# A change to a kernel

A Trainium2 kernel in Tile. Each change is traced through the code before it is run; then its result is given, and at the end why.

## The inputs

From the reference program:

~~~python
D_MODEL = 1024
BATCH = 1
SEQ = 1024
DEPTH = 2
HEAD_DIM = 64
N_MEM = 256
MEM_HEADS = 4
CROSS_WIDTH = MEM_HEADS * HEAD_DIM
MIX_WIDTH = 12 * HEAD_DIM
ATTN_WIDTH = MIX_WIDTH + CROSS_WIDTH
EPS = 1e-6
NEG = -1e30
MLA_HEADS = 12
MLA_Q_RANK = 384
MLA_KV_RANK = 256
MLA_NOPE = 64
MLA_ROPE = 32
MLA_V = 64
MLA_QK = MLA_NOPE + MLA_ROPE
ROPE_THETA = 10000.0
Q_BLOCK = 128
MLA_IN = MLA_Q_RANK + MLA_KV_RANK + MLA_ROPE + CROSS_WIDTH
SWA_Q_HEADS = 12
SWA_KV_HEADS = 4
SWA_GROUP = SWA_Q_HEADS // SWA_KV_HEADS
WINDOW = 128
SWA_IN = (SWA_Q_HEADS + 2 * SWA_KV_HEADS) * HEAD_DIM + CROSS_WIDTH
D_FF = 4 * D_MODEL
N_MLA_LAYERS = (DEPTH + 1) // 2
N_SWA_LAYERS = DEPTH // 2
kernel_name = "hybrid_mla_swa_sink_memx_sqrelu"
_drawn_inputs = setup_inputs
def setup_inputs(seed: int = 0) -> dict:
    key = jax.random.key(seed)
    ks = jax.random.split(key, 20)
    def w(k, shape, fan_in):
        return jax.random.normal(k, shape, jnp.float32) * (fan_in ** -0.5)
    def gain(k, shape):
        return 1.0 + 0.02 * jax.random.normal(k, shape, jnp.float32)
    x = jax.random.normal(ks[0], (BATCH, SEQ, D_MODEL), jnp.float32)
    mem = jax.random.normal(ks[1], (BATCH, N_MEM, D_MODEL), jnp.float32)
    offsets = jax.random.randint(ks[2], (BATCH, 1), 0, 1024, dtype=jnp.int32)
    positions = (offsets + jnp.arange(SEQ, dtype=jnp.int32)[None, :]).astype(jnp.int32)
    return {
        "x": x,
        "mem": mem,
        "positions": positions,
        "attn_norm_g": gain(ks[3], (DEPTH, D_MODEL)),
        "mlp_norm_g": gain(ks[4], (DEPTH, D_MODEL)),
        "mem_norm_g": gain(ks[5], (D_MODEL,)),
        "final_norm_g": gain(ks[6], (D_MODEL,)),
        "mla_w_in": w(ks[7], (N_MLA_LAYERS, D_MODEL, MLA_IN), D_MODEL),
        "mla_q_norm_g": gain(ks[8], (N_MLA_LAYERS, MLA_Q_RANK)),
        "mla_kv_norm_g": gain(ks[9], (N_MLA_LAYERS, MLA_KV_RANK)),
        "mla_w_uq": w(ks[10], (N_MLA_LAYERS, MLA_Q_RANK, MLA_HEADS * MLA_QK), MLA_Q_RANK),
        "mla_w_ukv": w(ks[11], (N_MLA_LAYERS, MLA_KV_RANK, MLA_HEADS * (MLA_NOPE + MLA_V)), MLA_KV_RANK),
        "swa_w_in": w(ks[12], (N_SWA_LAYERS, D_MODEL, SWA_IN), D_MODEL),
        "swa_sinks": 0.5 * jax.random.normal(ks[13], (N_SWA_LAYERS, SWA_Q_HEADS), jnp.float32),
        "w_mem_kv": w(ks[14], (DEPTH, D_MODEL, 2 * CROSS_WIDTH), D_MODEL),
        "w_o": w(ks[15], (DEPTH, ATTN_WIDTH, D_MODEL), ATTN_WIDTH),
        "mlp_w_up": w(ks[16], (DEPTH, D_MODEL, D_FF), D_MODEL),
        "mlp_w_down": w(ks[17], (DEPTH, D_FF, D_MODEL), D_FF),
    }
def setup_inputs(seed=0):
    import zlib
    import numpy as np
    out = dict(_drawn_inputs(seed))
    spreads = {}
    factors = {'attn_norm_g': 8.0,
     'mem_norm_g': 8.0,
     'final_norm_g': 20.532,
     'mla_q_norm_g': 8.0,
     'mla_kv_norm_g': 8.0,
     'swa_sinks': 161.588}
    for name, (base, spread) in spreads.items():
        noise = np.random.default_rng([zlib.crc32(name.encode()), seed]).standard_normal(out[name].shape)
        drawn = base * np.exp(spread * noise) if base else spread * noise
        out[name] = __import__('jax').numpy.asarray(drawn.astype(out[name].dtype))
    for name, factor in factors.items():
        out[name] = (out[name] * factor).astype(out[name].dtype)
    return out
~~~

## The kernel

This version passes the check below. Parts that the changes do not touch are left out, as marked.

~~~python
from contextlib import ExitStack
import numpy as np
import concourse.bass as bass
import concourse.tile as tile
from concourse import mybir
from concourse._compat import with_exitstack
F32 = mybir.dt.float32
F32R = mybir.dt.float32r
BF16 = mybir.dt.bfloat16
I32 = mybir.dt.int32
AF = mybir.ActivationFunctionType
ALU = mybir.AluOpType
AX = mybir.AxisListType.X
PSUM = bass.MemoryType.PSUM
DRAM = bass.MemoryType.DRAM
P = 128
D = 1024
S = 1024
NT = S // P
KT = D // P
FF = 4096
H = 12
EPS = 1e-6
NEG = -1e30
FAR = 1e33
QR, KVR, ROPE = 384, 256, 32
MLA_IN = 928
SWA_IN = 1536
MAGIC = 12582912.0
TWO_PI = 2.0 * np.pi
INV = [float(v) for v in (np.float32(10000.0) ** (-(np.arange(16, dtype=np.float32) * np.float32(2.0)) / np.float32(32.0))).astype(np.float32)]
SLOPES = [float(v) for v in (np.float32(2.0) ** (np.float32(-8.0) * (np.arange(12, dtype=np.float32) + np.float32(1.0)) / np.float32(12.0))).astype(np.float32)]
def parts(v, bits, n):
    out = []
    for _ in range(n):
        if v == 0.0:
            out.append(0.0)
            continue
        e = np.floor(np.log2(abs(v)))
        g = 2.0 ** (e - bits + 1)
        p = float(np.round(v / g) * g)
        out.append(p)
        v -= p
    return out
# ... lines 45 to 52 left out
):
# ... lines 54 to 57 left out
    def pool(name, side="left", space=None, bufs=1):
        kw = {"reuse_waits": "tile"}
        if space is not None:
            kw["space"] = space
        return tc.alloc_tile_pool(name=name, bufs=bufs, side=side, **kw)
    const = pool("const")
    ps_pool = pool("psum", space=PSUM)
    dram = ctx.enter_context(tc.tile_pool(name="dram", bufs=1, space=DRAM))
    def ps2(name):
        return ps_pool.tile([P, 1024], F32, tag="s", bufs=2, name=name)
    def ps1(name):
        return ps_pool.tile([P, 512], F32, tag="m", bufs=4, name=name)
    def f32(ap):
        return ap.bitcast(F32)
    def split(src, hi, lo, scale=None, lo_eng=None):
        if scale is None:
            nc.scalar.activation(hi, src, AF.Copy)
            (lo_eng or nc.vector).tensor_tensor(lo, src, f32(hi), ALU.subtract)
        else:
            nc.scalar.activation(hi, src, AF.Copy, scale=scale)
            nc.vector.scalar_tensor_tensor(lo, src, scale, f32(hi), ALU.mult, ALU.subtract)
    def mm3(ps, terms, first=True, last=True):
        n = len(terms)
        for i, (ah, al, bh, bl) in enumerate(terms):
            nc.tensor.matmul(ps, ah, bh, start=first and i == 0, stop=False)
            nc.tensor.matmul(ps, ah, bl, start=False, stop=False)
            nc.tensor.matmul(ps, al, bh, start=False, stop=last and i == n - 1)
    def mm3w(pss, terms):
        n = len(terms)
        for i, (ah, al, bs) in enumerate(terms):
            for ps, (bh, bl) in zip(pss, bs):
                nc.tensor.matmul(ps, ah, bh, start=i == 0, stop=False)
                nc.tensor.matmul(ps, ah, bl, start=False, stop=False)
            for ps, (bh, bl) in zip(pss, bs):
                nc.tensor.matmul(ps, al, bh, start=False, stop=i == n - 1)
    ident = const.tile([P, P], F32, name="ident")
    nc.gpsimd.memset(ident, 1.0)
    nc.gpsimd.affine_select(out=ident, in_=ident, compare_op=ALU.is_equal, fill=0.0, base=0, pattern=[[-1, P]], channel_multiplier=1)
    dmask = const.tile([P, P], F32, name="dmask")
    nc.gpsimd.memset(dmask, 0.0)
    nc.gpsimd.affine_select(out=dmask, in_=dmask, compare_op=ALU.is_ge, fill=NEG, base=0, pattern=[[-1, P]], channel_multiplier=1)
    eps_t = const.tile([P, 1], F32, name="eps_t")
    nc.gpsimd.memset(eps_t, EPS)
    sinks_b = const.tile([P, H], F32, name="sinks_b")
    nc.gpsimd.dma_start(out=sinks_b, in_=swa_sinks.partition_broadcast(P).rearrange("p o h -> p (o h)"))
    pos_i = const.tile([P, NT], I32, name="pos_i")
    with nc.allow_non_contiguous_dma(reason="positions, one per partition"):
        nc.gpsimd.dma_start(out=pos_i, in_=positions.rearrange("o (t p) -> p (o t)", p=P))
    def gain_b(pl, src, n, name):
        t = pl.tile([P, n], F32, name=name)
        nc.gpsimd.dma_start(out=t, in_=src.partition_broadcast(P))
        return t
    def gain_p(src, n, name):
        t = const.tile([P, n // P], F32, name=name)
        with nc.allow_non_contiguous_dma(reason="gains, one per partition"):
            nc.gpsimd.dma_start(out=t, in_=src.rearrange("(k p) -> p k", p=P))
        return t
# ... lines 115 to 120 left out
    def rstd_of(pl, src_parts, junk):
        k = len(src_parts)
        small_ct[0] += 1
        ss = pl.tile([P, 2], F32, tag="ss", bufs=4, name=f"ss{small_ct[0]}")
        rs = pl.tile([P, 2], F32, tag="rs", bufs=4, name=f"rs{small_ct[0]}")
        z = pl.tile([P, 2], F32, tag="zs", bufs=4, name=f"zs{small_ct[0]}")
# ... lines 127 to 137 left out
    def norm_y(pl, xt, name, bufs=2):
        y = pl.tile([P, D], F32, tag="y", bufs=bufs, name=f"y_{name}")
        rs = rstd_of(pl, [(xt, D)], y)
        nc.vector.tensor_scalar(y, xt, rs[:, 0:1], None, ALU.mult)
        return y
    def T_split(y, hi, lo, name):
        for a in range(0, KT, 4):
            ps = ps1(f"psT_{name}_{a}")
            for i in range(4):
                nc.tensor.transpose(ps[:, i * P : (i + 1) * P], y[:, (a + i) * P : (a + i + 1) * P], ident)
            split(ps.rearrange("p (k c) -> p k c", k=4), hi[:, a : a + 4], lo[:, a : a + 4])
    cosb = const.tile([P, NT, 16], F32, name="cosb")
    sinb = const.tile([P, NT, 16], F32, name="sinb")
    def rope_tables():
        tp = pool("ropet")
        V = nc.vector
        n = [0]
        def tmp():
            n[0] += 1
            return tp.tile([P, NT * 16], F32, name=f"rt{n[0]}")
        def rnd(src, mul):
            r = tmp()
            V.tensor_scalar(r, src, mul, MAGIC, ALU.mult, ALU.add)
            V.tensor_scalar(r, r, -MAGIC, None, ALU.add)
            return r
        def less(acc, k, c):
            V.scalar_tensor_tensor(acc, k, -c, acc, ALU.mult, ALU.add)
        def reduced(src):
            r = tmp()
            V.tensor_copy(r, src)
            k = rnd(src, 1.0 / TWO_PI)
            for c in parts(TWO_PI, 11, 4):
                less(r, k, c)
            return r
        def reduced_prod(h, c):
            k = rnd(h, c / TWO_PI)
            acc = tmp()
            V.memset(acc, 0.0)
            for pc, qc in zip(parts(c, 12, 4), parts(TWO_PI, 12, 4)):
                V.scalar_tensor_tensor(acc, h, pc, acc, ALU.mult, ALU.add)
                less(acc, k, qc)
            return acc
        posf = tp.tile([P, NT], F32, name="posf")
# ... lines 181 to 200 left out
        nc.scalar.activation(hs, th, AF.Sin, scale=0.5)
# ... lines 202 to 205 left out
    def rope(pl, src, dst, t, nh):
# ... lines 207 to 209 left out
        a = pl.tile([P, nh, 16], F32, tag="ra", bufs=2, name=f"ra{rope_ct[0]}")
        b = pl.tile([P, nh, 16], F32, tag="rb", bufs=2, name=f"rb{rope_ct[0]}")
        x1, x2 = src[:, :, 0:16], src[:, :, 16:32]
        V = nc.vector
# ... lines 214 to 221 left out
    def mem_kv(layer, kv, memT_h, memT_l, pl, wtag_bufs=3):
        wh = [pl.tile([P, KT, 256], F32R, name=f"wmh{layer}_{i}", tag=f"wmh{i}") for i in range(2)]
        wl = [pl.tile([P, KT, 256], F32R, name=f"wml{layer}_{i}", tag=f"wml{i}") for i in range(2)]
        for kt in range(KT):
            for i in range(2):
                raw = pl.tile([P, 256], F32, tag="wraw", bufs=wtag_bufs, name=f"wmr{layer}_{kt}_{i}")
# ... lines 228 to 236 left out
        for t in range(2):
# ... lines 238 to 240 left out
            split(pv, kv.v[:, t, :, 0:64], kv.v[:, t, :, 64:128])
    def dup_split(ps, kh, kl):
        nc.scalar.activation(kh[0:64], ps, AF.Copy)
        nc.scalar.activation(kh[64:128], ps, AF.Copy)
        nc.vector.tensor_tensor(kl[0:64], ps, f32(kh[0:64]), ALU.subtract)
        nc.vector.tensor_tensor(kl[64:128], ps, f32(kh[64:128]), ALU.subtract)
    def stack_split(ps, qs, scale):
        nc.scalar.activation(qs[0:64], ps, AF.Copy, scale=scale)
        nc.vector.scalar_tensor_tensor(qs[64:128], ps, scale, f32(qs[0:64]), ALU.mult, ALU.subtract)
    def add_halves(pl, ps, dst, n, name):
        tmp = pl.tile([64, 512], F32, tag="oh", bufs=2, name=f"oh_{name}")
        nc.scalar.activation(tmp[:, :n], ps[64:128, :n], AF.Copy)
        return tmp
    def pv_mm(po, terms):
        last = len(terms) - 1
        if not last:
            v_, ph, pl_, _ = terms[0]
            nc.tensor.matmul(po[0:64], v_[:, 0:64], ph, start=True, stop=False)
            nc.tensor.matmul(po[0:64], v_[:, 64:128], ph, start=False, stop=False)
            nc.tensor.matmul(po[0:64], v_[:, 0:64], pl_, start=False, stop=True)
            return
        for i, (v_, ph, pl_, c0) in enumerate(terms):
            if i:
                nc.tensor.matmul(po[0:64, c0:], v_[:, 0:64], pl_[:, c0:], start=False, stop=False)
            nc.tensor.matmul(po[:, c0:], v_, ph[:, c0:], start=i == 0, stop=i == last)
            if i == 0:
                nc.tensor.matmul(po[0:64], v_[:, 0:64], pl_, start=False, stop=False)
    def cross(layer, kv, qc, oc, pl):
        pv_, pT = {}, {}
        def c_qk(n):
            nm = f"{layer}_{n}"
            ps = ps2(f"pscx{nm}")
            for h in range(4):
                o = ps[:, h * 256 : (h + 1) * 256]
                q = qc[:, h, n * P : (n + 1) * P]
                nc.tensor.matmul(o, q, kv.kh[:, h, :], start=True, stop=False)
                nc.tensor.matmul(o, q, kv.kl[:, h, :], start=False, stop=True)
            pv_[n] = softmax4(pl, ps, nm)
        def c_T(n):
            g, b = n // 2, n % 2
            if b == 0:
                pT[g] = [pl.tile([P, 4, 2, 256], F32R, tag=f"cp{e}", bufs=1, name=f"cp{e}{layer}_{g}") for e in "hl"]
            p = pv_.pop(n)
            for j in range(2):
                pt = ps1(f"pscT{layer}_{n}_{j}")
                for i in range(4):
                    nc.tensor.transpose(pt[:, i * P : (i + 1) * P], p[:, j * 512 + i * P : j * 512 + (i + 1) * P], ident)
                for e in range(2):
                    o = [t[:, 2 * j + e, :, b * P : (b + 1) * P] for t in pT[g]]
                    split(pt[:, e * 256 : (e + 1) * 256].rearrange("p (k c) -> p k c", k=2), o[0], o[1])
        def c_pv(g):
            th, tl = pT.pop(g)
            for h in range(4):
                po = ps1(f"psco{layer}_{g}_{h}")[:, :256]
                pv_mm(po, [(kv.v[:, k, h, :], th[:, h, k, :], tl[:, h, k, :], 0) for k in range(2)])
                tmp = add_halves(pl, po, None, 256, f"c{layer}_{g}_{h}")
                r = slice((h % 2) * 64, (h % 2) * 64 + 64)
                nc.vector.tensor_tensor(oc[r, h // 2, g * 256 : (g + 1) * 256], po[0:64, :], tmp[:, :256], ALU.add)
# ... lines 299 to 305 left out
    def softmax4(pl, ps, nm):
        p = pl.tile([P, 1024], F32, tag="cp", bufs=2, name=f"cp{nm}")
        st = pl.tile([P, 12], F32, tag="cst", bufs=4, name=f"cst{nm}")
        nmx, sm, rc = st[:, 0:4], st[:, 4:8], st[:, 8:12]
        nc.vector.reduce_max(nmx, ps.rearrange("p (h k) -> p h k", h=4), axis=AX, negate=True)
        for h in range(4):
            nc.scalar.activation(p[:, h * 256 : (h + 1) * 256], ps[:, h * 256 : (h + 1) * 256], AF.Exp, bias=nmx[:, h : h + 1], accum_out=sm[:, h : h + 1])
        nc.vector.reciprocal(rc, sm)
        for h in range(4):
            nc.vector.tensor_scalar(p[:, h * 256 : (h + 1) * 256], p[:, h * 256 : (h + 1) * 256], rc[:, h : h + 1], None, ALU.mult)
        return p
    def mem_T(pl):
        mh = pl.tile([P, KT, 256], F32R, name="memTh")
        ml = pl.tile([P, KT, 256], F32R, name="memTl")
        for t in range(2):
            xt = pl.tile([P, D], F32, tag="xt", bufs=2, name=f"mem{t}")
            nc.sync.dma_start(out=xt, in_=mem[t * P : (t + 1) * P, :])
            y = norm_y(pl, xt, f"mem{t}")
            T_split(y, mh[:, :, t * P : (t + 1) * P], ml[:, :, t * P : (t + 1) * P], f"mem{t}")
        return mh, ml
    def kv_tiles(pl, layer):
        kv = MemKV()
        kv.kh = pl.tile([P, 4, 256], F32R, name=f"kmh{layer}")
        kv.kl = pl.tile([P, 4, 256], F32R, name=f"kml{layer}")
        kv.v = pl.tile([P, 2, 4, 128], F32R, name=f"vm{layer}")
        return kv
    ocp = pool("ocp")
    oc = ocp.tile([P, 2, S], F32, name="oc")
    xq = pool("xq")
    qc = xq.tile([P, 4, S], F32R, name="qc0")
    kv0 = kv_tiles(xq, 0)
    cp = pool("cp", "right")
    cTh = cp.tile([P, 5, S], F32R, name="cTh")
    cTl = cp.tile([P, 5, S], F32R, name="cTl")
    krT = cp.tile([32, S], F32, name="krT")
    pa = pool("pa")
    xts = []
    def load_x(t):
        xt = pa.tile([P, D], F32, tag="xt", bufs=2, name=f"x0_{t}")
        nc.sync.dma_start(out=xt, in_=x[t * P : (t + 1) * P, :])
        return xt
    xts = [load_x(0), load_x(1)]
    wih = pa.tile([P, KT, MLA_IN], F32R, name="wih")
    wil = pa.tile([P, KT, MLA_IN], F32R, name="wil")
    for kt in range(KT):
        raw = pa.tile([P, MLA_IN], F32, tag="wraw", bufs=2, name=f"wir{kt}")
# ... lines 352 to 354 left out
    CQC, CKR = 640, 896
    xT, cs_ = {}, {}
    def a_T(t):
        y = norm_y(pa, xts[t], f"a{t}")
        xh = pa.tile([P, KT, P], F32R, tag="xh", bufs=2, name=f"xh{t}")
        xl = pa.tile([P, KT, P], F32R, tag="xl", bufs=2, name=f"xl{t}")
        T_split(y, xh, xl, f"a{t}")
        if t + 2 < NT:
            xts.append(load_x(t + 2))
        xT[t] = (xh, xl)
    def a_in(t):
        xh, xl = xT.pop(t)
        ps = ps2(f"psin{t}")
        mm3w([ps[:, 0:512], ps[:, 512:MLA_IN]],
             [(xh[:, kt, :], xl[:, kt, :], [(wih[:, kt, 0:512], wil[:, kt, 0:512]), (wih[:, kt, 512:MLA_IN], wil[:, kt, 512:MLA_IN])]) for kt in range(KT)])
        c = pa.tile([P, MLA_IN], F32, tag="c", bufs=2, name=f"c{t}")
        rs = rstd_of(pa, [(ps[:, 0:QR], QR), (ps[:, QR : QR + KVR], KVR)], c)
        nc.vector.tensor_scalar(c[:, 0:QR], ps[:, 0:QR], rs[:, 0:1], None, ALU.mult)
        nc.vector.tensor_scalar(c[:, QR : QR + KVR], ps[:, QR : QR + KVR], rs[:, 1:2], None, ALU.mult)
        nc.scalar.activation(c[:, CQC : CQC + 256], ps[:, 672:928], AF.Copy, scale=0.125)
        rope(pa, ps[:, 640:672].rearrange("p (h c) -> p h c", h=1), c[:, CKR : CKR + 32].rearrange("p (h c) -> p h c", h=1), t, 1)
        cs_[t] = c
# ... lines 377 to 379 left out
        pt = [ps1(f"psct{t}_{i}") for i in range(2)]
# ... lines 381 to 383 left out
        pv = [q.rearrange("p (k c) -> p k c", k=4) for q in pt]
# ... lines 385 to 403 left out
    kv_d = [dram.tile([P, 1024], F32, name=f"kvd{i}") for i in range(3)]
# ... lines 405 to 409 left out
    qn = qnp.tile([P, 6, S], F32, name="qn")
    kvp = pool("kvp")
    kn = kvp.tile([P, 6, S], F32, name="kn")
    v = kvp.tile([P, NT, H * 64], F32, name="v")
    qr = kvp.tile([P, 3, S], F32, name="qr")
    krs = kvp.tile([32, S], F32, name="krs")
    nc.vector.tensor_copy(krs, krT)
    wu = pool("wu", "right")
    def wpair(k, n, name):
        return [wu.tile([P, k, n], F32R, name=f"{name}{e}") for e in "hl"]
    wqn, wqr, wkn, wkv = wpair(3, 768, "wqn"), wpair(3, 384, "wqr"), wpair(2, 768, "wkn"), wpair(2, 768, "wkv")
    def split_cols(raw, dst, kt, h0, nh, c0, w, g):
        o = [d[:, kt, h0 * w : (h0 + nh) * w].rearrange("p (h c) -> p h c", c=w) for d in dst]
        split(raw[:, :, c0 : c0 + w], o[0], o[1], scale=g[:, kt : kt + 1])
    for kt in range(2):
        for i in range(2):
            raw = wu.tile([P, 6, 128], F32, tag="wraw", bufs=2, name=f"wkr{kt}_{i}")
# ... lines 427 to 429 left out
    for kt in range(3):
        for i in range(2):
            raw = wu.tile([P, 6, 96], F32, tag="wraw", bufs=2, name=f"wqr{kt}_{i}")
# ... lines 433 to 437 left out
        ps = ps2(f"pskn{j}")
# ... lines 439 to 441 left out
        ps = ps2(f"psqn{j}")
# ... lines 443 to 445 left out
    for t in range(NT):
        sl = slice(t * P, (t + 1) * P)
        ps = ps2(f"psv{t}")
# ... lines 449 to 453 left out
        qt = wu.tile([P, 384], F32, tag="qt", bufs=2, name=f"qt{t}")
        rope(wu, pq.rearrange("p (h c) -> p h c", h=H), qt.rearrange("p (h c) -> p h c", h=H), t, H)
        pt = ps1(f"psqt{t}")[:, 0:384]
# ... lines 457 to 461 left out
    at = pool("at", "right")
    SC = float(np.float32(96.0 ** -0.5))
    def head_tiles(h):
        r = slice((h % 2) * 64, (h % 2) * 64 + 64)
        q32 = at.tile([96, S], F32, tag="q32", bufs=1, name=f"q32_{h}")
        k32 = at.tile([96, S], F32, tag="k32", bufs=1, name=f"k32_{h}")
        nc.sync.dma_start(out=q32[0:64], in_=qn[r, h // 2, :])
        nc.sync.dma_start(out=q32[64:96], in_=qr[(h % 4) * 32 : (h % 4) * 32 + 32, h // 4, :])
        nc.sync.dma_start(out=k32[0:64], in_=kn[r, h // 2, :])
        nc.sync.dma_start(out=k32[64:96], in_=krs)
        qh = at.tile([96, S], F32R, tag="qh", bufs=2, name=f"qh{h}")
        ql = at.tile([96, S], F32R, tag="ql", bufs=2, name=f"ql{h}")
        kh = at.tile([96, S], F32R, tag="kh", bufs=2, name=f"kh{h}")
        kl = at.tile([96, S], F32R, tag="kl", bufs=2, name=f"kl{h}")
        vv = at.tile([P, NT, 128], F32R, tag="vv", bufs=2, name=f"vv{h}")
        split(q32, qh, ql, lo_eng=nc.gpsimd)
        split(k32, kh, kl, lo_eng=nc.gpsimd)
        split(v[:, :, h * 64 : (h + 1) * 64], vv[:, :, 0:64], vv[:, :, 64:128], lo_eng=nc.gpsimd)
        return qh, ql, kh, kl, vv
    def qk(h, tl, i):
        qh, ql, kh, kl, _ = tl
        n = (i + 1) * P
        ps = ps2(f"pss{h}_{i}")
        qs = slice(i * P, (i + 1) * P)
        segs = [(a, min(a + 512, n)) for a in range(0, n, 512)]
        for (qq, kk, st) in ((qh, kh, 0), (qh, kl, 1), (ql, kh, 2)):
            for a, b in segs:
                nc.tensor.matmul(ps[:, a:b], qq[:, qs], kk[:, a:b], start=st == 0, stop=st == 2)
        nc.vector.tensor_tensor(ps[:, n - P : n], ps[:, n - P : n], dmask, ALU.add)
        st = at.tile([P, 4], F32, tag="st", bufs=6, name=f"st{h}_{i}")
        nc.vector.reduce_max(st[:, 0:1], ps[:, :n], axis=AX, negate=True)
        nc.vector.tensor_scalar(st[:, 1:2], st[:, 0:1], SC, None, ALU.mult)
        p = at.tile([P, S], F32, tag="p", bufs=3, name=f"p{h}_{i}")
        nc.scalar.activation(p[:, :n], ps[:, :n], AF.Exp, bias=st[:, 1:2], scale=SC, accum_out=st[:, 2:3])
        nc.vector.reciprocal(st[:, 3:4], st[:, 2:3])
        nc.vector.tensor_scalar(p[:, :n], p[:, :n], st[:, 3:4], None, ALU.mult)
        return p
    def pT_of(h, i, p, pth, ptl):
        n = i + 1
        b = (i % 2) * P
        for a in range(0, n, 4):
            w = min(4, n - a)
            pt = ps1(f"pspt{h}_{i}_{a}")
            for k in range(w):
                nc.tensor.transpose(pt[:, k * P : (k + 1) * P], p[:, (a + k) * P : (a + k + 1) * P], ident)
            split(pt[:, : w * P].rearrange("p (k c) -> p k c", k=w), pth[:, a : a + w, b : b + P], ptl[:, a : a + w, b : b + P])
    def pv(h, g, vv, pth, ptl):
        po = ps1(f"pso{h}_{g}")[:, 0:256]
        n = 2 * g + 2
        order = [0, 1] if g == 0 else [0, n - 1] + list(range(1, n - 1))
        pv_mm(po, [(vv[:, k, :], pth[:, k, :], ptl[:, k, :], P if k == n - 1 and g else 0) for k in order])
        tmp = add_halves(at, po, None, 256, f"m{h}_{g}")
        r = slice((h % 2) * 64, (h % 2) * 64 + 64)
        nc.vector.tensor_tensor(qn[r, h // 2, g * 256 : (g + 1) * 256], po[0:64, :], tmp[:, :256], ALU.add)
    units = [(h, g) for h in range(H) for g in range(4)]
    tiles = {0: head_tiles(0)}
    back = []
    for (h, g) in units:
        if g == 2 and h + 1 < H:
            tiles[h + 1] = head_tiles(h + 1)
        ps_ = [qk(h, tiles[h], 2 * g + b) for b in range(2)]
        if back:
            pv(*back.pop())
        pth = at.tile([P, NT, 256], F32R, tag="pth", bufs=2, name=f"pth{h}_{g}")
        ptl = at.tile([P, NT, 256], F32R, tag="ptl", bufs=2, name=f"ptl{h}_{g}")
        if g == 0:
            nc.gpsimd.memset(f32(pth[:, 1, 0:P]), 0.0)
            nc.gpsimd.memset(f32(ptl[:, 1, 0:P]), 0.0)
        for b in range(2):
            pT_of(h, 2 * g + b, ps_[b], pth, ptl)
        back.append((h, g, tiles[h][4], pth, ptl))
    pv(*back.pop())
    at.release()
    kvp.release()
    x1 = dram.tile([S, D], F32, name="x1")
    def wo_phase(layer, x_src, o_at, xt, xnh, xnl, wd, side):
# ... lines 538 to 540 left out
        def prep(half):
            r = []
            for j in range(4):
                raw = wd.raw.tile([P, 2, 512], F32, tag="raw", bufs=2, name=f"wor{layer}_{half}_{j}")
                nc.sync.dma_start(out=raw, in_=w_o[layer].rearrange("(k p) n -> p k n", p=P)[:, 2 * j : 2 * j + 2, half * 512 : half * 512 + 512])
                wh = wd.d.tile([P, 2, 512], F32R, tag="dh", bufs=4, name=f"woh{layer}_{half}_{j}")
                wl = wd.d.tile([P, 2, 512], F32R, tag="dl", bufs=4, name=f"wol{layer}_{half}_{j}")
                split(raw, wh, wl)
                r += [(wh[:, i, :], wl[:, i, :]) for i in range(2)]
            return r
        for half in range(2):
# ... lines 552 to 554 left out
            def o_split(t):
                r = []
                for k0 in (0, 4):
                    oh = pe.tile([P, 4, P], F32R, tag="oh4", bufs=3, name=f"oh{layer}_{half}_{t}_{k0}")
                    ol = pe.tile([P, 4, P], F32R, tag="ol4", bufs=3, name=f"ol{layer}_{half}_{t}_{k0}")
                    for src, a, b in o_at(t, k0):
                        split(src, oh[:, a:b, :], ol[:, a:b, :])
                    r += [(oh[:, i, :], ol[:, i, :]) for i in range(4)]
                os_[t] = r
            def xT_(t):
                T_split(ys.pop(t), xnh[:, :, t * P : (t + 1) * P], xnl[:, :, t * P : (t + 1) * P], f"m{layer}_{t}")
# ... lines 566 to 577 left out
    def mlp(layer, xt, xnh, xnl, wd, hp, done):
        NF = FF // P
        wu_v = mlp_w_up[layer].rearrange("(k p) f -> p k f", p=P)
        def up_w(f):
            raw = wd.raw.tile([P, KT, P], F32, tag="raw", bufs=2, name=f"wur{layer}_{f}")
            nc.sync.dma_start(out=raw, in_=wu_v[:, :, f * P : (f + 1) * P])
            nc.gpsimd.tensor_tensor(raw, raw, g_mlp[layer].unsqueeze(2).to_broadcast([P, KT, P]), ALU.mult)
            wh = wd.s.tile([P, KT, P], F32R, tag="uh", bufs=2, name=f"wuh{layer}_{f}")
            wl = wd.s.tile([P, KT, P], F32R, tag="ul", bufs=2, name=f"wul{layer}_{f}")
            split(raw, wh, wl)
            return wh, wl
        def dn_w(f):
            raw = wd.raw.tile([P, D], F32, tag="raw", bufs=2, name=f"wdr{layer}_{f}")
            nc.sync.dma_start(out=raw, in_=mlp_w_down[layer, f * P : (f + 1) * P, :])
            wh = wd.d.tile([P, D], F32R, tag="dh", bufs=4, name=f"wdh{layer}_{f}")
            wl = wd.d.tile([P, D], F32R, tag="dl", bufs=4, name=f"wdl{layer}_{f}")
            split(raw, wh, wl)
            return wh, wl
        def up(f, w):
            wh, wl = w
            hh = hp.tile([P, S], F32R, tag="hh", bufs=4, name=f"hh{layer}_{f}")
            hl = hp.tile([P, S], F32R, tag="hl", bufs=4, name=f"hl{layer}_{f}")
            for i, s in enumerate(halves):
                ps = ps1(f"psup{layer}_{f}_{i}")
                mm3(ps, [(wh[:, k, :], wl[:, k, :], xnh[:, k, s], xnl[:, k, s]) for k in range(KT)])
                r = hp.tile([P, 512], F32, tag="r", bufs=2, name=f"r{layer}_{f}_{i}")
                q = hp.tile([P, 512], F32, tag="q", bufs=2, name=f"q{layer}_{f}_{i}")
# ... lines 605 to 608 left out
            return hh, hl
        def down(c, hs, ws, last):
            for t in range(NT):
                ts = slice(t * P, (t + 1) * P)
                ps = ps2(f"psdn{layer}_{c}_{t}")
                mm3w([ps[:, s] for s in halves],
                     [(hs[i][0][:, ts], hs[i][1][:, ts], [(ws[i][0][:, s], ws[i][1][:, s]) for s in halves]) for i in range(2)])
                nc.vector.tensor_tensor(xt[:, t, :], ps, xt[:, t, :], ALU.add)
                if last:
                    done(t)
# ... lines 619 to 621 left out
        def do_up(f):
            if f + 1 < NF:
                uw[f + 1] = up_w(f + 1)
            hs[f] = up(f, uw.pop(f))
# ... lines 626 to 636 left out
    xnh = xnp.tile([P, KT, S], F32R, name="xnh0")
    xnl = xnp.tile([P, KT, S], F32R, name="xnl0")
# ... lines 639 to 641 left out
    xt0 = xp.tile([P, NT, D], F32, name="xt0")
    wd.d = pool("wdn", "right")
    def o_at0(t, k0):
        sl = slice(t * P, (t + 1) * P)
        return [(qn[:, 0:4, sl], 0, 4)] if k0 == 0 else [(qn[:, 4:6, sl], 0, 2), (oc[:, :, sl], 2, 4)]
# ... lines 647 to 650 left out
    def done0(t):
        nc.gpsimd.dma_start(out=x1[t * P : (t + 1) * P, :], in_=xt0[:, t, :])
        y = norm_y(hp, xt0[:, t, :], f"b{t}")
        T_split(y, xnh[:, :, t * P : (t + 1) * P], xnl[:, :, t * P : (t + 1) * P], f"b{t}")
# ... lines 655 to 659 left out
    qc1 = x2p.tile([P, 4, S], F32R, name="qc1")
    v1 = x2p.tile([P, NT, 4, 128], F32R, name="v1")
    kh1 = x2p.tile([P, 4, S], F32R, name="kh1")
    kl1 = x2p.tile([P, 4, S], F32R, name="kl1")
    q1 = x2p.tile([P, H, S], F32R, name="q1")
    wsv = swa_w_in[0].rearrange("(k p) f -> p k f", p=P)
    uct = [0]
    def in_w(c0, step=64):
        uct[0] += 1
        raw = wd.raw.tile([P, KT, P], F32, tag="raw", bufs=2, name=f"wsr{uct[0]}")
# ... lines 670 to 675 left out
        wh = wd.s.tile([P, KT, P], F32R, tag="uh", bufs=2, name=f"wsh{uct[0]}")
        wl = wd.s.tile([P, KT, P], F32R, tag="ul", bufs=2, name=f"wsl{uct[0]}")
        split(raw, wh, wl)
        return wh, wl
    def feat(w, sink):
        wh, wl = w
        for i, s in enumerate(halves):
            ps = ps1(f"psf{uct[0]}_{i}")
            mm3(ps, [(wh[:, k, :], wl[:, k, :], xnh[:, k, s], xnl[:, k, s]) for k in range(KT)])
            for e in range(2):
                sink(ps[e * 64 : e * 64 + 64], e, s)
# ... lines 687 to 697 left out
    for n, (c0, sink) in enumerate(jobs):
# ... lines 699 to 701 left out
        if sink == "v":
            j = (c0 - 1024) // P
            for i, s in enumerate(halves):
                ps = ps1(f"psv1_{j}_{i}")
                mm3(ps, [(w[0][:, k, :], w[1][:, k, :], xnh[:, k, s], xnl[:, k, s]) for k in range(KT)])
                vT = wd.raw.tile([P, 512], F32, tag="vT", bufs=2, name=f"vT{j}_{i}")
# ... lines 708 to 721 left out
    o1 = op.tile([P, 8, S], F32, name="o1")
    for d_, t_ in zip(kv_d, (kv1.kh.rearrange("p h c -> p (h c)"), kv1.kl.rearrange("p h c -> p (h c)"), kv1.v.rearrange("p t h c -> p (t h c)"))):
        nc.gpsimd.dma_start(out=t_, in_=d_)
    pw = pool("pw", "right")
    cross(1, kv1, qc1, o1[:, 6:8, :], pw)
    pw.release()
    pw = pool("pw2", "right")
    posb = pw.tile([P, S], I32, name="posb")
    nc.gpsimd.dma_start(out=posb, in_=positions[0].partition_broadcast(P))
    def dist_tile(n):
        k0 = max(0, n - 1) * P
        w = (n + 1) * P - k0
        di = pw.tile([P, 256], I32, tag="di", bufs=2, name=f"di{n}")
        df = pw.tile([P, 256], F32, tag="df", bufs=2, name=f"df{n}")
        nc.gpsimd.tensor_tensor(di[:, :w], pos_i[:, n : n + 1].to_broadcast([P, w]), posb[:, k0 : k0 + w], ALU.subtract)
        nc.gpsimd.tensor_copy(df[:, :w], di[:, :w])
        if n:
            nc.gpsimd.affine_select(out=df[:, 0:P], in_=df[:, 0:P], compare_op=ALU.is_gt, fill=FAR, base=0, pattern=[[1, P]], channel_multiplier=-1)
        nc.gpsimd.affine_select(out=df[:, w - P : w], in_=df[:, w - P : w], compare_op=ALU.is_ge, fill=FAR, base=0, pattern=[[-1, P]], channel_multiplier=1)
        return df, k0, w
    for n in range(NT):
        df, k0, w = dist_tile(n)
        qs = slice(n * P, (n + 1) * P)
        nk = w // P
        for g in range(4):
            nm = f"{n}_{g}"
            ps = ps2(f"psw{nm}")
            p = pw.tile([P, 3, 256], F32, tag="p", bufs=2, name=f"sp{nm}")
            st = pw.tile([P, 20], F32, tag="st", bufs=4, name=f"sst{nm}")
            mx, ng, sm, es, rc = (st[:, 4 * i : 4 * i + 3] for i in range(5))
            for e in range(3):
                h = 3 * g + e
                o = ps[:, e * 256 : e * 256 + w]
                nc.tensor.matmul(o, q1[:, h, qs], kh1[:, g, k0 : k0 + w], start=True, stop=False)
                nc.tensor.matmul(o, q1[:, h, qs], kl1[:, g, k0 : k0 + w], start=False, stop=True)
                nc.vector.scalar_tensor_tensor(p[:, e, :w], df[:, :w], -SLOPES[h], o, ALU.mult, ALU.add)
            sk = sinks_b[:, 3 * g : 3 * g + 3]
            nc.vector.reduce_max(mx, p[:, :, :w], axis=AX)
            nc.vector.tensor_tensor(mx, mx, sk, ALU.max)
            nc.vector.tensor_scalar(ng, mx, -1.0, None, ALU.mult)
            nc.vector.tensor_tensor(es, sk, mx, ALU.subtract)
            nc.scalar.activation(es, es, AF.Exp)
            for e in range(3):
                nc.scalar.activation(p[:, e, :w], p[:, e, :w], AF.Exp, bias=ng[:, e : e + 1], accum_out=sm[:, e : e + 1])
            nc.vector.tensor_tensor(sm, sm, es, ALU.add)
            nc.vector.reciprocal(rc, sm)
            nc.gpsimd.tensor_tensor(p[:, :, :w], p[:, :, :w], rc.unsqueeze(2).to_broadcast([P, 3, w]), ALU.mult)
            pth = pw.tile([P, 2, 384], F32R, tag="pth", bufs=2, name=f"sph{nm}")
            ptl = pw.tile([P, 2, 384], F32R, tag="ptl", bufs=2, name=f"spl{nm}")
            for k in range(nk):
                pt = ps1(f"pswt{nm}_{k}")[:, 0:384]
                for e in range(3):
                    nc.tensor.transpose(pt[:, e * P : (e + 1) * P], p[:, e, k * P : (k + 1) * P], ident)
                split(pt, pth[:, k, :], ptl[:, k, :])
            po = ps1(f"pswo{nm}")[:, 0:384]
            pv_mm(po, [(v1[:, k0 // P + k, g, :], pth[:, k, :], ptl[:, k, :], 0) for k in range(nk)])
            tmp = add_halves(pw, po, None, 384, f"w{nm}") if n else None
            for e in range(3):
                h = 3 * g + e
                r = slice((h % 2) * 64, (h % 2) * 64 + 64)
                if n:
                    nc.vector.tensor_tensor(o1[r, h // 2, qs], po[0:64, e * P : (e + 1) * P], tmp[:, e * P : (e + 1) * P], ALU.add)
                else:
                    nc.vector.tensor_copy(o1[r, h // 2, qs], po[0:64, e * P : (e + 1) * P])
# ... lines 786 to 789 left out
    xnh = xnp.tile([P, KT, S], F32R, name="xnh1")
    xnl = xnp.tile([P, KT, S], F32R, name="xnl1")
# ... lines 792 to 794 left out
    xt1 = xp.tile([P, NT, D], F32, name="xt1")
# ... lines 796 to 800 left out
    def done1(t):
        y = hp.tile([P, D], F32, tag="y", bufs=2, name=f"yf{t}")
        rs = rstd_of(hp, [(xt1[:, t, :], D)], y)
        nc.vector.scalar_tensor_tensor(y, xt1[:, t, :], rs[:, 0:1], gf, ALU.mult, ALU.mult)
        nc.sync.dma_start(out=out[t * P : (t + 1) * P, :], in_=y)
# ... lines 806 to 813 left out
_INS = ['x', 'mem', 'positions', 'attn_norm_g', 'mlp_norm_g', 'mem_norm_g', 'final_norm_g',
        'mla_w_in', 'mla_q_norm_g', 'mla_kv_norm_g', 'mla_w_uq', 'mla_w_ukv',
        'swa_w_in', 'swa_sinks', 'w_mem_kv', 'w_o', 'mlp_w_up', 'mlp_w_down']
_OUTS = [((1, 1024, 1024), 'float32')]
def kernel(**inputs):
# ... lines 819 to 825 left out
    for name in _INS:
        a = _np.ascontiguousarray(inputs[name])
        arrays[f"in_{name}_dram"] = a
        args.append(nc.dram_tensor(f"in_{name}_dram", a.shape, _mybir.dt.from_np(a.dtype), kind="ExternalInput").ap())
    for i, (shape, dtype) in enumerate(_OUTS):
        dt = _mybir.dt.from_np(_np.dtype(dtype))
        args.append(nc.dram_tensor(f"out_{i}_dram", shape, dt, kind="ExternalOutput").ap())
# ... lines 833 to 838 left out
~~~

## The check

Each version is built for the chip and then run in the instruction-level simulator with its race detector on. The run must end, and the outputs must be finite and agree with the reference within bounds. A version can fail by a data race, a semaphore race, a deadlock, NaN or inf, wrong values, a read of memory that it has not written, or a refusal by the build. The simulator fills memory that was never written with NaN and refuses most reads of bytes that still belong to an earlier tile. Tile gives a tile its slot at its first write; tiles of one tag take their slots in the order in which the code first writes them, while other ready work may be reordered; a deadlock over slots is found when the kernel is built.

## Change 1, to the kernel above

~~~diff
--- before.py
+++ after.py
@@ -96,6 +96,9 @@
     dmask = const.tile([P, P], F32, name="dmask")
     nc.gpsimd.memset(dmask, 0.0)
     nc.gpsimd.affine_select(out=dmask, in_=dmask, compare_op=ALU.is_ge, fill=NEG, base=0, pattern=[[-1, P]], channel_multiplier=1)
+    dmaskT = const.tile([P, P], F32, name="dmaskT")
+    nc.gpsimd.memset(dmaskT, 0.0)
+    nc.gpsimd.affine_select(out=dmaskT, in_=dmaskT, compare_op=ALU.is_ge, fill=NEG, base=0, pattern=[[1, P]], channel_multiplier=-1)
     eps_t = const.tile([P, 1], F32, name="eps_t")
     nc.gpsimd.memset(eps_t, EPS)
     sinks_b = const.tile([P, H], F32, name="sinks_b")
@@ -461,6 +464,17 @@
     cp.release()
     at = pool("at", "right")
     SC = float(np.float32(96.0 ** -0.5))
+    bufs_ = []
+    for i in range(3):
+        bufs_.append([at.tile([97, S], F32R, name=f"{n}{i}") for n in ("qh", "ql", "kh", "kl")])
+        nc.gpsimd.memset(f32(bufs_[i][2][96:97]), 1.0)
+        nc.gpsimd.memset(f32(bufs_[i][3][96:97]), 0.0)
+    vbufs = []
+    for i in range(2):
+        vb = (at.tile([P, NT, 128], F32R, name=f"vh{i}"), at.tile([P, NT, 64], F32R, name=f"vl{i}"), at.tile([P, NT, 128], F32, name=f"vf{i}"))
+        nc.gpsimd.memset(f32(vb[0][:, :, 64:128]), 1.0)
+        nc.gpsimd.memset(vb[2][:, :, 64:128], 1.0)
+        vbufs.append(vb)
     def head_tiles(h):
         r = slice((h % 2) * 64, (h % 2) * 64 + 64)
         q32 = at.tile([96, S], F32, tag="q32", bufs=1, name=f"q32_{h}")
@@ -469,68 +483,109 @@
         nc.sync.dma_start(out=q32[64:96], in_=qr[(h % 4) * 32 : (h % 4) * 32 + 32, h // 4, :])
         nc.sync.dma_start(out=k32[0:64], in_=kn[r, h // 2, :])
         nc.sync.dma_start(out=k32[64:96], in_=krs)
-        qh = at.tile([96, S], F32R, tag="qh", bufs=2, name=f"qh{h}")
-        ql = at.tile([96, S], F32R, tag="ql", bufs=2, name=f"ql{h}")
-        kh = at.tile([96, S], F32R, tag="kh", bufs=2, name=f"kh{h}")
-        kl = at.tile([96, S], F32R, tag="kl", bufs=2, name=f"kl{h}")
-        vv = at.tile([P, NT, 128], F32R, tag="vv", bufs=2, name=f"vv{h}")
-        split(q32, qh, ql, lo_eng=nc.gpsimd)
-        split(k32, kh, kl, lo_eng=nc.gpsimd)
-        split(v[:, :, h * 64 : (h + 1) * 64], vv[:, :, 0:64], vv[:, :, 64:128], lo_eng=nc.gpsimd)
-        return qh, ql, kh, kl, vv
-    def qk(h, tl, i):
-        qh, ql, kh, kl, _ = tl
+        qh, ql, kh, kl = bufs_[h % 3]
+        split(q32, qh[0:96], ql[0:96], lo_eng=nc.gpsimd)
+        split(k32, kh[0:96], kl[0:96], lo_eng=nc.gpsimd)
+    def v_tiles(h):
+        vh, vl, vf = vbufs[h % 2]
+        src = v[:, :, h * 64 : (h + 1) * 64]
+        nc.scalar.activation(vh[:, :, 0:64], src, AF.Copy)
+        nc.gpsimd.tensor_tensor(vl, src, f32(vh[:, :, 0:64]), ALU.subtract)
+        nc.vector.tensor_copy(vf[:, :, 0:64], src)
+    m8s = {}
+    def row_max(h, i):
+        if i == 0:
+            m8s[h] = at.tile([P, NT], F32, tag="m8", bufs=2, name=f"m8_{h}")
+        qh, ql, kh, kl = bufs_[h % 3]
         n = (i + 1) * P
-        ps = ps2(f"pss{h}_{i}")
-        qs = slice(i * P, (i + 1) * P)
-        segs = [(a, min(a + 512, n)) for a in range(0, n, 512)]
-        for (qq, kk, st) in ((qh, kh, 0), (qh, kl, 1), (ql, kh, 2)):
-            for a, b in segs:
-                nc.tensor.matmul(ps[:, a:b], qq[:, qs], kk[:, a:b], start=st == 0, stop=st == 2)
+        ps = ps2(f"psx{h}_{i}")
+        for a in range(0, n, 512):
+            b = min(a + 512, n)
+            nc.tensor.matmul(ps[:, a:b], qh[0:96, i * P : (i + 1) * P], kh[0:96, a:b], start=True, stop=True)
         nc.vector.tensor_tensor(ps[:, n - P : n], ps[:, n - P : n], dmask, ALU.add)
-        st = at.tile([P, 4], F32, tag="st", bufs=6, name=f"st{h}_{i}")
-        nc.vector.reduce_max(st[:, 0:1], ps[:, :n], axis=AX, negate=True)
-        nc.vector.tensor_scalar(st[:, 1:2], st[:, 0:1], SC, None, ALU.mult)
-        p = at.tile([P, S], F32, tag="p", bufs=3, name=f"p{h}_{i}")
-        nc.scalar.activation(p[:, :n], ps[:, :n], AF.Exp, bias=st[:, 1:2], scale=SC, accum_out=st[:, 2:3])
-        nc.vector.reciprocal(st[:, 3:4], st[:, 2:3])
-        nc.vector.tensor_scalar(p[:, :n], p[:, :n], st[:, 3:4], None, ALU.mult)
-        return p
-    def pT_of(h, i, p, pth, ptl):
-        n = i + 1
-        b = (i % 2) * P
-        for a in range(0, n, 4):
-            w = min(4, n - a)
-            pt = ps1(f"pspt{h}_{i}_{a}")
-            for k in range(w):
-                nc.tensor.transpose(pt[:, k * P : (k + 1) * P], p[:, (a + k) * P : (a + k + 1) * P], ident)
-            split(pt[:, : w * P].rearrange("p (k c) -> p k c", k=w), pth[:, a : a + w, b : b + P], ptl[:, a : a + w, b : b + P])
-    def pv(h, g, vv, pth, ptl):
-        po = ps1(f"pso{h}_{g}")[:, 0:256]
-        n = 2 * g + 2
-        order = [0, 1] if g == 0 else [0, n - 1] + list(range(1, n - 1))
-        pv_mm(po, [(vv[:, k, :], pth[:, k, :], ptl[:, k, :], P if k == n - 1 and g else 0) for k in order])
-        tmp = add_halves(at, po, None, 256, f"m{h}_{g}")
-        r = slice((h % 2) * 64, (h % 2) * 64 + 64)
-        nc.vector.tensor_tensor(qn[r, h // 2, g * 256 : (g + 1) * 256], po[0:64, :], tmp[:, :256], ALU.add)
-    units = [(h, g) for h in range(H) for g in range(4)]
-    tiles = {0: head_tiles(0)}
-    back = []
-    for (h, g) in units:
-        if g == 2 and h + 1 < H:
-            tiles[h + 1] = head_tiles(h + 1)
-        ps_ = [qk(h, tiles[h], 2 * g + b) for b in range(2)]
-        if back:
-            pv(*back.pop())
-        pth = at.tile([P, NT, 256], F32R, tag="pth", bufs=2, name=f"pth{h}_{g}")
-        ptl = at.tile([P, NT, 256], F32R, tag="ptl", bufs=2, name=f"ptl{h}_{g}")
-        if g == 0:
-            nc.gpsimd.memset(f32(pth[:, 1, 0:P]), 0.0)
-            nc.gpsimd.memset(f32(ptl[:, 1, 0:P]), 0.0)
-        for b in range(2):
-            pT_of(h, 2 * g + b, ps_[b], pth, ptl)
-        back.append((h, g, tiles[h][4], pth, ptl))
-    pv(*back.pop())
+        nc.vector.reduce_max(m8s[h][:, i : i + 1], ps[:, :n], axis=AX, negate=True)
+    def max_row(h):
+        qh, ql, kh, kl = bufs_[h % 3]
+        pt = ps1(f"psxt{h}")[0:8, 0:P]
+        nc.tensor.transpose(pt, m8s.pop(h), ident)
+        mh = at.tile([8, P], F32R, tag="mh", bufs=2, name=f"mh{h}")
+        ml = at.tile([8, P], F32R, tag="ml", bufs=2, name=f"ml{h}")
+        split(pt, mh, ml)
+        nc.sync.dma_start(out=f32(qh[96:97, :]), in_=f32(mh))
+        nc.sync.dma_start(out=f32(ql[96:97, :]), in_=f32(ml))
+    blocks = [(0, k) for k in range(4)] + [(1, k) for k in (0, 4, 5, 6, 7, 1, 2, 3)]
+    WHOLE = {(1, k) for k in range(8)}
+    probs, po_ = {}, {}
+    def scores(h, G, k):
+        qh, ql, kh, kl = bufs_[h % 3]
+        c0 = max(0, k - 4 * G) * P
+        ks = slice(k * P, (k + 1) * P)
+        qs = slice(G * 512 + c0, G * 512 + 512)
+        ps = ps1(f"pss{h}_{G}_{k}")[:, c0:]
+        nc.tensor.matmul(ps, kh[:, ks], qh[:, qs], start=True, stop=False)
+        nc.tensor.matmul(ps, kh[:, ks], ql[:, qs], start=False, stop=False)
+        nc.tensor.matmul(ps, kl[:, ks], qh[:, qs], start=False, stop=True)
+        if k >= 4 * G:
+            nc.vector.tensor_tensor(ps[:, 0:P], ps[:, 0:P], dmaskT, ALU.add)
+        p = at.tile([P, 512], F32, tag="p", bufs=5, name=f"p{h}_{G}_{k}")
+        nc.scalar.activation(p[:, c0:], ps, AF.Exp, scale=SC)
+        if (G, k) in WHOLE:
+            probs[(h, G, k)] = (p,)
+            return
+        ph = at.tile([P, 512], F32R, tag="ph", bufs=4, name=f"ph{h}_{G}_{k}")
+        pl = at.tile([P, 512], F32R, tag="pl", bufs=4, name=f"pl{h}_{G}_{k}")
+        split(p[:, c0:], ph[:, c0:], pl[:, c0:])
+        probs[(h, G, k)] = (ph, pl)
+    def values(h, G, k):
+        vh, vl, vf = vbufs[h % 2]
+        c0 = max(0, k - 4 * G) * P
+        order = [b[1] for b in blocks if b[0] == G]
+        first, last = k == order[0], k == order[-1]
+        if first:
+            po_[G] = ps1(f"pso{h}_{G}")
+        po = po_[G]
+        pr = probs.pop((h, G, k))
+        if len(pr) == 1:
+            nc.tensor.matmul(po[:, c0:], vf[:, k, :], pr[0][:, c0:], start=first, stop=last)
+        else:
+            ph, pl = pr
+            nc.tensor.matmul(po[:, c0:], vh[:, k, :], ph[:, c0:], start=first, stop=False)
+            nc.tensor.matmul(po[0:64, c0:], vl[:, k, :], ph[:, c0:], start=False, stop=False)
+            if first and G == 0:
+                probs["late"] = pl
+            else:
+                nc.tensor.matmul(po[:, c0:], vh[:, k, :], pl[:, c0:], start=False, stop=last and G == 1)
+            if last and G == 0:
+                nc.tensor.matmul(po, vh[:, 0, :], probs.pop("late"), start=False, stop=True)
+        if last:
+            tmp = at.tile([64, 512], F32, tag="rc", bufs=2, name=f"rc{h}_{G}")
+            nc.vector.reciprocal(tmp, po[64:128])
+            r = slice((h % 2) * 64, (h % 2) * 64 + 64)
+            nc.vector.tensor_tensor(qn[r, h // 2, G * 512 : (G + 1) * 512], po[0:64], tmp, ALU.mult)
+    head_tiles(0)
+    v_tiles(0)
+    head_tiles(1)
+    for i in range(NT):
+        row_max(0, i)
+    max_row(0)
+    LV = 2
+    seq = [(h,) + b for h in range(H) for b in blocks]
+    for n in range(len(seq) + LV):
+        if n < len(seq):
+            h, G, k = seq[n]
+            j = n % len(blocks)
+            scores(h, G, k)
+            if h + 1 < H:
+                if j < NT:
+                    row_max(h + 1, j)
+                if j == NT:
+                    max_row(h + 1)
+                if j == 6:
+                    v_tiles(h + 1)
+            if j == 2 and h + 2 < H:
+                head_tiles(h + 2)
+        if n >= LV:
+            values(*seq[n - LV])
     at.release()
     kvp.release()
     x1 = dram.tile([S, D], F32, name="x1")
@@ -739,50 +794,70 @@
             nc.gpsimd.affine_select(out=df[:, 0:P], in_=df[:, 0:P], compare_op=ALU.is_gt, fill=FAR, base=0, pattern=[[1, P]], channel_multiplier=-1)
         nc.gpsimd.affine_select(out=df[:, w - P : w], in_=df[:, w - P : w], compare_op=ALU.is_ge, fill=FAR, base=0, pattern=[[-1, P]], channel_multiplier=1)
         return df, k0, w
-    for n in range(NT):
-        df, k0, w = dist_tile(n)
+    dts, sps, spT = {}, {}, {}
+    def s_qk(n, g):
+        if g == 0:
+            dts[n] = dist_tile(n)
+        df, k0, w = dts[n]
         qs = slice(n * P, (n + 1) * P)
-        nk = w // P
-        for g in range(4):
-            nm = f"{n}_{g}"
-            ps = ps2(f"psw{nm}")
-            p = pw.tile([P, 3, 256], F32, tag="p", bufs=2, name=f"sp{nm}")
-            st = pw.tile([P, 20], F32, tag="st", bufs=4, name=f"sst{nm}")
-            mx, ng, sm, es, rc = (st[:, 4 * i : 4 * i + 3] for i in range(5))
+        nm = f"{n}_{g}"
+        ps = ps2(f"psw{nm}")
+        p = pw.tile([P, 3, 256], F32, tag="p", bufs=4, name=f"sp{nm}")
+        st = pw.tile([P, 20], F32, tag="st", bufs=6, name=f"sst{nm}")
+        mx, ng, sm, es, rc = (st[:, 4 * i : 4 * i + 3] for i in range(5))
+        for e in range(3):
+            h = 3 * g + e
+            o = ps[:, e * 256 : e * 256 + w]
+            nc.tensor.matmul(o, q1[:, h, qs], kh1[:, g, k0 : k0 + w], start=True, stop=False)
+            nc.tensor.matmul(o, q1[:, h, qs], kl1[:, g, k0 : k0 + w], start=False, stop=True)
+            nc.vector.scalar_tensor_tensor(p[:, e, :w], df[:, :w], -SLOPES[h], o, ALU.mult, ALU.add)
+        sk = sinks_b[:, 3 * g : 3 * g + 3]
+        nc.vector.reduce_max(mx, p[:, :, :w], axis=AX)
+        nc.vector.tensor_tensor(mx, mx, sk, ALU.max)
+        nc.vector.tensor_scalar(ng, mx, -1.0, None, ALU.mult)
+        nc.vector.tensor_tensor(es, sk, mx, ALU.subtract)
+        nc.scalar.activation(es, es, AF.Exp)
+        for e in range(3):
+            nc.scalar.activation(p[:, e, :w], p[:, e, :w], AF.Exp, bias=ng[:, e : e + 1], accum_out=sm[:, e : e + 1])
+        nc.vector.tensor_tensor(sm, sm, es, ALU.add)
+        nc.vector.reciprocal(rc, sm)
+        nc.gpsimd.tensor_tensor(p[:, :, :w], p[:, :, :w], rc.unsqueeze(2).to_broadcast([P, 3, w]), ALU.mult)
+        sps[(n, g)] = p
+    def s_T(n, g):
+        nm = f"{n}_{g}"
+        p = sps.pop((n, g))
+        w = dts[n][2]
+        pth = pw.tile([P, 2, 384], F32R, tag="pth", bufs=2, name=f"sph{nm}")
+        ptl = pw.tile([P, 2, 384], F32R, tag="ptl", bufs=2, name=f"spl{nm}")
+        for k in range(w // P):
+            pt = ps1(f"pswt{nm}_{k}")[:, 0:384]
             for e in range(3):
-                h = 3 * g + e
-                o = ps[:, e * 256 : e * 256 + w]
-                nc.tensor.matmul(o, q1[:, h, qs], kh1[:, g, k0 : k0 + w], start=True, stop=False)
-                nc.tensor.matmul(o, q1[:, h, qs], kl1[:, g, k0 : k0 + w], start=False, stop=True)
-                nc.vector.scalar_tensor_tensor(p[:, e, :w], df[:, :w], -SLOPES[h], o, ALU.mult, ALU.add)
-            sk = sinks_b[:, 3 * g : 3 * g + 3]
-            nc.vector.reduce_max(mx, p[:, :, :w], axis=AX)
-            nc.vector.tensor_tensor(mx, mx, sk, ALU.max)
-            nc.vector.tensor_scalar(ng, mx, -1.0, None, ALU.mult)
-            nc.vector.tensor_tensor(es, sk, mx, ALU.subtract)
-            nc.scalar.activation(es, es, AF.Exp)
-            for e in range(3):
-                nc.scalar.activation(p[:, e, :w], p[:, e, :w], AF.Exp, bias=ng[:, e : e + 1], accum_out=sm[:, e : e + 1])
-            nc.vector.tensor_tensor(sm, sm, es, ALU.add)
-            nc.vector.reciprocal(rc, sm)
-            nc.gpsimd.tensor_tensor(p[:, :, :w], p[:, :, :w], rc.unsqueeze(2).to_broadcast([P, 3, w]), ALU.mult)
-            pth = pw.tile([P, 2, 384], F32R, tag="pth", bufs=2, name=f"sph{nm}")
-            ptl = pw.tile([P, 2, 384], F32R, tag="ptl", bufs=2, name=f"spl{nm}")
-            for k in range(nk):
-                pt = ps1(f"pswt{nm}_{k}")[:, 0:384]
-                for e in range(3):
-                    nc.tensor.transpose(pt[:, e * P : (e + 1) * P], p[:, e, k * P : (k + 1) * P], ident)
-                split(pt, pth[:, k, :], ptl[:, k, :])
-            po = ps1(f"pswo{nm}")[:, 0:384]
-            pv_mm(po, [(v1[:, k0 // P + k, g, :], pth[:, k, :], ptl[:, k, :], 0) for k in range(nk)])
-            tmp = add_halves(pw, po, None, 384, f"w{nm}") if n else None
-            for e in range(3):
-                h = 3 * g + e
-                r = slice((h % 2) * 64, (h % 2) * 64 + 64)
-                if n:
-                    nc.vector.tensor_tensor(o1[r, h // 2, qs], po[0:64, e * P : (e + 1) * P], tmp[:, e * P : (e + 1) * P], ALU.add)
-                else:
-                    nc.vector.tensor_copy(o1[r, h // 2, qs], po[0:64, e * P : (e + 1) * P])
+                nc.tensor.transpose(pt[:, e * P : (e + 1) * P], p[:, e, k * P : (k + 1) * P], ident)
+            split(pt, pth[:, k, :], ptl[:, k, :])
+        spT[(n, g)] = (pth, ptl)
+    def s_pv(n, g):
+        nm = f"{n}_{g}"
+        pth, ptl = spT.pop((n, g))
+        _, k0, w = dts[n]
+        qs = slice(n * P, (n + 1) * P)
+        po = ps1(f"pswo{nm}")[:, 0:384]
+        pv_mm(po, [(v1[:, k0 // P + k, g, :], pth[:, k, :], ptl[:, k, :], 0) for k in range(w // P)])
+        tmp = add_halves(pw, po, None, 384, f"w{nm}") if n else None
+        for e in range(3):
+            h = 3 * g + e
+            r = slice((h % 2) * 64, (h % 2) * 64 + 64)
+            if n:
+                nc.vector.tensor_tensor(o1[r, h // 2, qs], po[0:64, e * P : (e + 1) * P], tmp[:, e * P : (e + 1) * P], ALU.add)
+            else:
+                nc.vector.tensor_copy(o1[r, h // 2, qs], po[0:64, e * P : (e + 1) * P])
+    su = [(n, g) for n in range(NT) for g in range(4)]
+    for k in range(len(su) + 3):
+        if k < len(su):
+            s_qk(*su[k])
+        if 0 <= k - 3 < len(su):
+            s_pv(*su[k - 3])
+        if 0 <= k - 2 < len(su):
+            s_T(*su[k - 2])
     pw.release()
     kv1p.release()
     x2p.release()
~~~

### Trace

1. Hunks in order.
- Hunk 1: new const tile `dmaskT` [128,128] F32, written by a GpSimd memset and `affine_select`.
- Hunk 2: persistent tiles in `at`: three sets of qh/ql/kh/kl [97,S] F32R and two sets of vh/vl/vf, plus memsets.
- Hunk 3: MLA attention rewritten with transposed scores. It adds `row_max` (PSUM tag "s"), `max_row`, `scores` and `values` (PSUM tag "m"), SBUF tags m8, mh, ml, ph, pl, rc, and two DMAs into row 96.
- Hunk 4: SWA loop split into `s_qk`, `s_T`, `s_pv`; "p" bufs 2→4, "st" bufs 4→6.

2. SBUF space during `at`, per partition. Does the new pool fit?
- New `at`, large tiles: `bufs_` 12 × 4096 B = 48 KiB. `vbufs` 2 × (4+2+4) = 20 KiB. q32 and k32 8 KiB. p 5 × 2 = 10 KiB, ph and pl 8 + 8 KiB, rc 4 KiB.
- Small tiles: mh and ml 4 × 512 B = 2 KiB; m8 2 × 32 B. Total about 108 KiB.
- Old `at`: 8 + 32 + 8 (vv) + 12 (p) + 32 (pth, ptl) = 92 KiB plus st. Growth is 16 KiB, plus 512 B for `dmaskT`.
- Live beside it: qn 24, kvp 24+24+12+4 = 64, oc 8, const about 3 KiB. That gives 99 + 108 = 207 KiB.
- `xq` holds 16 + 12 = 28 KiB. With the old `at`, 99 + 28 + 92 = 219 KiB would exceed the limit, so the passing code must have released it earlier.

3. The Trainium skill, SBUF — State Buffer, gives about 208 KiB usable. The total is within 5 KiB, so it is added in bytes.
- `at`: 49152 + 20480 + 8192 + 10240 + 16384 + 4096 + 2048 + 64 = 110656.
- qn 24576, kvp 65536, oc 8192: 98304.
- const, printed tiles: ident, dmask, dmaskT 1536; cosb and sinb 1024; eps_t, sinks_b and pos_i about 128 with padding. Sum 2688.
- Printed total: 211648, leaving about 1,200 B.
- The `gain_p` tiles in lines 115 to 120 are left out; each is at most 32 B per row.
- The printed tiles fit. The left-out `gain_p` tiles add to this, so the margin is thin but not shown to be exceeded.

4. Row 96. Who writes it before the 97-row matmuls read it?
- kh[96] = 1.0 and kl[96] = 0.0 come from the memsets, once per set; `split` writes only [0:96].
- qh[96] and ql[96] come from the `max_row` DMAs. `max_row(0)` precedes the loop, and `max_row(h+1)` runs at j == 8 of head h.
- `pt` [8,128] holds in row i the negated maxima of query tile i. The DMA flattens it into [1,1024] in the order i·128+p, the query index.
- Source and destination shapes differ ([8,128] against [1,1024]) with equal element counts, and both sides are viewed through `f32()`, so no cast arises. The Trainium skill does not say whether the builder accepts such a pair.
- The score becomes k·q − max through kh[96]·(qh[96]+ql[96]); the kl term adds 0.

5. F32R operands written through F32 views. The original already has `nc.gpsimd.memset(f32(pth...))`, but a DMA into `f32(qh[96:97])` is a new kind of writer. The bytes of mh and ml are already rounded by `split`, so the values are right. A builder check on such a producer is not visible in the printed lines and remains a risk.

6. Numbers. Can exp overflow?
- The maximum comes from hi·hi alone over the same causal set. The difference from the full score is the rounding of the hi parts, small relative to the score, and scaled by SC ≈ 0.1.
- The same shift appears in the numerator and in the denominator, so it cancels.
- `dmaskT` keeps j − p ≥ 0, query ≥ key, which is right for the transposed diagonal block. exp(SC·−1e30) = 0.
- The denominator is near or above 1, so `reciprocal` is finite.

7. Accumulation in `po`.
- G=0: k=0 with start=True writes all 128 partitions × 512 columns. vl adds into [0:64]. k=1..3 add at c0 = 128, 256, 384, and the held `pl` closes the group full-width with stop=True.
- G=1: order 0,4,5,6,7,1,2,3. The first and last have c0 = 0, and both operands are F32 (vf, p).
- Columns 64:128 of vh and vf are ones, so po[64:128] is the row sum. p, ph and pl are read only at [c0:], which is what was written.
- The final multiply takes one PSUM input and `tmp` from SBUF, which is legal. It overwrites qn rows of head h, already copied by `head_tiles(h)`.

8. PSUM tag "m", 4 slots. Is there a slot cycle?
- At most two long-lived tiles could overlap. po0 is first written at n=2 and released after the multiply at n=5; po1 is first written at n=6 and released at n=13; the next po0 is written at n=14.
- In the order of the code one `po` is held at a time, leaving three slots for `pss` and `psxt`. Their releases depend on Exp and `split`, not on later tiles of the tag.

9. SBUF tags.
- p (5): for G=1 a tile lives from scores(n) to values at n+2, three at once.
- pl (4): tiles for k=0..3 fill four slots. The held one is read at n=5; the next pl tile is written at n=12.
- `bufs_`: `head_tiles(h+2)` at j=2 writes set (h−1)%3, whose last score was traced at n=12h−1.
- `vbufs`: `v_tiles(h+1)` at j=6 overwrites head h−1's set, last read at j=1 of head h. Head h+1 first reads it at n=12(h+1)+2.
- m8 is filled at j=0..7 and transposed at j=8. For h=11 all prefetches are guarded off, and n=144,145 drain `values`.

10. SWA pipeline. p(k) is read by `s_T` at step k+2, three live of 4. pth(k) is written at k+2 and read at k+3 before pth(k+1) is written. df is read only in `s_qk`; later stages use the integers in `dts`. Growth is 6 KiB and the total cannot be formed. The arithmetic matches the original.

11. Weighing. No printed line yields a race, stale read, slot cycle or wrong value. The open risks are all build refusals: the SBUF margin near 1 KiB, the reshaping DMA, and its write into F32R tiles. The riskiest new access is the read of qh[96] in `scores`, closed by `nc.sync.dma_start(out=f32(qh[96:97, :]), in_=f32(mh))` traced one head ahead. The forecast is a pass, with refusal by the build as the runner-up.

Verdict before the run: it passes the check (chance of passing: 57 in 100).

### Result

The version passed the check.

## Why change 1 passed

A near version produced NaN or inf:

~~~text
NonfiniteError: dt.float32@pss0_0_0_2845_set:[[512, 128], [1, 512]]_acted has 51 nonfinite elements, 0.07781982421875%
~~~

From that version to this one:

~~~diff
--- before.py
+++ after.py
@@ -97,4 +97,7 @@
     nc.gpsimd.memset(dmask, 0.0)
     nc.gpsimd.affine_select(out=dmask, in_=dmask, compare_op=ALU.is_ge, fill=NEG, base=0, pattern=[[-1, P]], channel_multiplier=1)
+    dmaskT = const.tile([P, P], F32, name="dmaskT")
+    nc.gpsimd.memset(dmaskT, 0.0)
+    nc.gpsimd.affine_select(out=dmaskT, in_=dmaskT, compare_op=ALU.is_ge, fill=NEG, base=0, pattern=[[1, P]], channel_multiplier=-1)
     eps_t = const.tile([P, 1], F32, name="eps_t")
     nc.gpsimd.memset(eps_t, EPS)
@@ -523,8 +526,8 @@
         nc.tensor.matmul(ps, kh[:, ks], ql[:, qs], start=False, stop=False)
         nc.tensor.matmul(ps, kl[:, ks], qh[:, qs], start=False, stop=True)
+        if k >= 4 * G:
+            nc.vector.tensor_tensor(ps[:, 0:P], ps[:, 0:P], dmaskT, ALU.add)
         p = at.tile([P, 512], F32, tag="p", bufs=5, name=f"p{h}_{G}_{k}")
         nc.scalar.activation(p[:, c0:], ps, AF.Exp, scale=SC)
-        if k >= 4 * G:
-            nc.gpsimd.affine_select(out=p[:, c0 : c0 + P], in_=p[:, c0 : c0 + P], compare_op=ALU.is_ge, fill=0.0, base=0, pattern=[[1, P]], channel_multiplier=-1)
         if (G, k) in WHOLE:
             probs[(h, G, k)] = (p,)
~~~

The weakest place is the unbiased `nc.scalar.activation(p[:, c0:], ps, AF.Exp, scale=SC)` in `scores`. Its only shift arrives through row 96 of qh and ql, and `row_max` takes that maximum after adding `dmask`, so it bounds only keys at or before the query. In a diagonal block the future keys are unbounded by it. The line `nc.vector.tensor_tensor(ps[:, 0:P], ps[:, 0:P], dmaskT, ALU.add)` under `if k >= 4 * G` drives them to about -1e30 before Exp, which then gives 0.

The near version had no `dmaskT` and zeroed those entries after Exp with `affine_select`. Its message names `pss0_0_0`, the scores of head 0, G=0, k=0: 51 non-finite elements of 128 × 512 = 65536, which is 0.078%. Columns 128 to 511 of that tile hold causal pairs only, and the passing version changes the input of Exp only at the future keys of the first 128 columns, so the overflow lies among those.

The rule comes from the code and the message: an element that enters Exp unmasked and far above the subtracted maximum can overflow, and the check stops at inf on the way. The later fill would likely have overwritten the inf on a chip (not run). The original was protected because `qk` added `dmask` before both `reduce_max` and Exp.

The trace in hindsight. Step 6 decided it: it matched the causal maximum with `dmaskT` and noted that the masked entries exponentiate to 0, though it did not state that the mask must come before Exp.

Step 10 holds in "read at k+3 before pth(k+1) is written", since `s_pv` precedes `s_T` in the loop, and the sums of step 3 hold on recount (110656, 98304, 211648). Step 2 is false in its size of the old `at`: it leaves out the tag "oh" that `add_halves(at, ...)` allocates, 2 × 2 KiB. The old pool is 96 KiB plus st, the growth is 12 KiB and the sum with `xq` is 223 KiB. The error did not touch the verdict.

Steps 2 and 3 rested on left-out lines: the release of `xq`, qn's pool staying live, the `gain_p` tiles and an assumed padding. The result settles, for the build and the simulator only, the SBUF fit, the [8,128] to [1,1024] DMA and its write through `f32()` into F32R tiles.

To carry over. When a softmax subtracts a maximum computed in a separate masked pass, check that every score entering Exp is either inside the set that maximum covers or masked before Exp; zeroing after Exp lets uncovered entries overflow first.
